# A change to a kernel

A Trainium2 kernel in raw Bass. Each change is traced through the code before it is run; then its result is given, and at the end why.

## The inputs

From the reference program:

~~~python
D_MODEL = 1024
BATCH = 1
SEQ = 512
DEPTH = 2
DEC_BATCH = 8
DEC_SEQ = 8
PAST_LEN = 1024
PAGE_SIZE = 128
MIX_WIDTH = D_MODEL
HEAD_DIM = 64
NSA_HEADS = 8
NSA_KV_HEADS = 2
NSA_GROUP = NSA_HEADS // NSA_KV_HEADS
NSA_WIDTH = NSA_HEADS * HEAD_DIM
KV_WIDTH = NSA_KV_HEADS * HEAD_DIM
CMP_STRIDE = 16
CMP_BLOCK = 2 * CMP_STRIDE
CMP_HIDDEN = 4 * HEAD_DIM
SLC_BLOCK = 64
SLC_TOP_N = 16
WINDOW = 512
SLC_QBLK = 64
WIN_QBLK = 128
FORCED_SCORE = 1.0e4
N_KV_SLOTS = 4
HG_WIDTH = MIX_WIDTH - NSA_WIDTH
HG_HEADS = 4
HG_DK = HG_WIDTH // HG_HEADS
HG_DV = HG_DK
HG_CHUNK = 32
D_FF = 4 * D_MODEL
ROPE_THETA = 10000.0
EPS = 1e-6
PROJ_SIZES = [NSA_WIDTH] + [KV_WIDTH] * 6 + [3 * NSA_HEADS] + [HG_WIDTH] * 4
IN_WIDTH = sum(PROJ_SIZES)
kernel_name = 'nsa_hgrn2_parallel_hybrid_step'
_drawn_inputs = setup_inputs
def setup_inputs(seed: int = 0) -> dict:
    key = jax.random.key(seed)
    ks = jax.random.split(key, 24)
    n_pages = PAST_LEN // PAGE_SIZE
    n_used = DEC_BATCH * n_pages
    n_pool = n_used + n_used // 4
    win_buf = min(WINDOW, PAST_LEN)
    def nrm(k, shape, scale):
        return scale * jax.random.normal(k, shape, jnp.float32)
    def gain(k, shape):
        return 1.0 + nrm(k, shape, 0.02)
    page_table = jax.random.permutation(ks[5], n_pool)[:n_used].reshape(DEC_BATCH, n_pages).astype(jnp.int32)
    return {
        'x_prompt': nrm(ks[0], (BATCH, SEQ, D_MODEL), 1.0),
        'x_sample': nrm(ks[1], (DEC_BATCH, DEC_SEQ, D_MODEL), 1.0),
        'cache_nsa_kv': nrm(ks[2], (DEPTH, n_pool, PAGE_SIZE, N_KV_SLOTS, NSA_KV_HEADS, HEAD_DIM), 1.0),
        'cache_win_kv': nrm(ks[3], (DEPTH, DEC_BATCH, win_buf, 2, NSA_KV_HEADS, HEAD_DIM), 1.0),
        'state_hgrn': nrm(ks[4], (DEPTH, DEC_BATCH, HG_HEADS, HG_DK, HG_DV), 0.5),
        'page_table': page_table,
        'attn_norm_g': gain(ks[6], (DEPTH, D_MODEL)),
        'w_in': nrm(ks[7], (DEPTH, D_MODEL, IN_WIDTH), D_MODEL ** -0.5),
        'q_norm_g': gain(ks[8], (DEPTH, HEAD_DIM)),
        'k_norm_g': gain(ks[9], (DEPTH, 3, HEAD_DIM)),
        'cmp_pos': nrm(ks[10], (DEPTH, 2, CMP_BLOCK, HEAD_DIM), 0.1),
        'cmp_w1': nrm(ks[11], (DEPTH, 2, CMP_BLOCK * HEAD_DIM, CMP_HIDDEN), (CMP_BLOCK * HEAD_DIM) ** -0.5),
        'cmp_b1': nrm(ks[12], (DEPTH, 2, CMP_HIDDEN), 0.01),
        'cmp_w2': nrm(ks[13], (DEPTH, 2, CMP_HIDDEN, HEAD_DIM), CMP_HIDDEN ** -0.5),
        'hg_lb_param': nrm(ks[14], (DEPTH, HG_WIDTH), 0.1),
        'hg_norm_g': gain(ks[15], (DEPTH, HG_DV)),
        'w_out': nrm(ks[16], (DEPTH, MIX_WIDTH, D_MODEL), MIX_WIDTH ** -0.5),
        'mlp_norm_g': gain(ks[17], (DEPTH, D_MODEL)),
        'w_up': nrm(ks[18], (DEPTH, D_MODEL, D_FF), D_MODEL ** -0.5),
        'w_down': nrm(ks[19], (DEPTH, D_FF, D_MODEL), D_FF ** -0.5),
    }
def setup_inputs(seed=0):
    import zlib
    import numpy as np
    out = dict(_drawn_inputs(seed))
    spreads = {}
    factors = {'q_norm_g': 8.0, 'k_norm_g': 3.837, 'cmp_b1': 8.0, 'hg_norm_g': 6.23, 'mlp_norm_g': 3.662}
    for name, (base, spread) in spreads.items():
        noise = np.random.default_rng([zlib.crc32(name.encode()), seed]).standard_normal(out[name].shape)
        drawn = base * np.exp(spread * noise) if base else spread * noise
        out[name] = jnp.asarray(drawn.astype(out[name].dtype))
    for name, factor in factors.items():
        out[name] = (out[name] * factor).astype(out[name].dtype)
    return out
~~~

## The kernel

This version passes the check below. Parts that the changes do not touch are left out, as marked.

~~~python
from contextlib import ExitStack
import numpy as np
import concourse.bass as bass
from concourse import mybir
F32 = mybir.dt.float32
F32R = mybir.dt.float32r
I32 = mybir.dt.int32
U32 = mybir.dt.uint32
ALU = mybir.AluOpType
ACT = mybir.ActivationFunctionType
AX = mybir.AxisListType.X
P = 128
DM = 1024
KC = DM // P
SEQ = 512
NB = 8
DT = 8
NS = NB * DT
N = SEQ + NS
HALF = N // 2
NT = SEQ // P
TT = NT + 1
DEPTH = 2
HD = 64
NH = 8
NKV = 2
# ... lines 27 to 29 left out
NPG = PAST // PAGE
HH = 4
# ... lines 32 to 42 left out
SLOT = 4096
EPS = 1e-6
NEG = -1e30
C_Q, C_KV, C_WIN, C_HQ, C_HF, C_HI, C_HG, C_END = 0, 512, 1024, 1304, 1816, 2328, 2840, 3352
# ... lines 47 to 49 left out
def _constants():
    cols = []
# ... lines 52 to 75 left out
    rows = np.arange(P)
# ... lines 77 to 89 left out
    return np.concatenate(cols, axis=1)
CONSTANTS = _constants()
def rows_of(t):
    return P if t < NT else NS
def build(nc, x_prompt, x_sample, cache_nsa_kv, cache_win_kv, state_hgrn, page_table,
# ... lines 95 to 98 left out
    with ExitStack() as ctx:
        def sb(name, cols, dt=F32):
            return ctx.enter_context(nc.sbuf_tensor(name, [P, cols], dt))
        sems, owned, free = {}, [], []
        def sem(name):
            if name not in sems:
                if not free:
                    owned.append(ctx.enter_context(nc.semaphore(f"{name}_{len(owned)}")))
                    free.append(owned[-1])
                sems[name] = free.pop()
            return sems[name]
        lasting = {}
        def lasting_sem(name):
            if name not in lasting:
                lasting[name] = ctx.enter_context(nc.semaphore(name))
            return lasting[name]
        made = {}
        def step(eng, ins, name):
            made[name] = made.get(name, 0) + 1
            ins.then_inc(sem(name), 1)
            eng.wait_ge(sem(name), made[name])
        cst = sb("cst", CONSTANTS.shape[1])
        pages = ctx.enter_context(nc.sbuf_tensor("pages", [1, NB * NPG], I32))
        XT = sb("XT", KC * N)[:, :].rearrange("p (c n) -> p c n", c=KC)
        OT_ = sb("OT", KC * N)
        OT = OT_[:, :].rearrange("p (c n) -> p c n", c=KC)
        rstd = sb("rstd", N)
        rtok = sb("rtok", TT)[:, :]
        par_all = sb("par_all", DEPTH * 40)[:, :].rearrange("p (l c) -> p l c", l=DEPTH)
        par = sb("par", 40)
        lbt = sb("lbt", 40)
        eps = sb("epsc", 1)[:, 0:1]
        one = sb("onec", 1)[:, 0:1]
        gain = sb("gain", 3 * HD)
        psum = ctx.enter_context(nc.psum_tensor("bank", [P, 8 * 512], F32))
        bank = [psum[:, i * 512:(i + 1) * 512] for i in range(8)]
# ... lines 135 to 141 left out
        def const(name, rows=P):
            o, w = CONST_W[name]
            return cst[0:rows, o:o + w]
        ident, ones, ones64 = const("ident"), const("ones"), const("ones64")
        G_ATTN, G_MLP, G_HG, G_KC, P_B1, P_LBA, P_OM, P_LNOM, P_HB = 0, 8, 16, 17, 18, 22, 26, 30, 34
# ... lines 147 to 150 left out
        GW = 256
        GWX = (C_HQ - C_KV) // 3
        RAW = sb("RAW", 2 * KC * GWX)
# ... lines 154 to 160 left out
        P_LB, NROW = P_LBA, P_LBA + HH
# ... lines 162 to 165 left out
        def granule_of_projection(l, c, w):
            return w_in[l].rearrange("(c p) n -> p c n", p=P)[:, :, c:c + w]
        W0 = RAW[:, 0:KC * GW].rearrange("p (c n) -> p c n", c=KC)
        def w0_part(i):
            return wx_half(i, KC * GW).rearrange("p (c n) -> p c n", c=KC)
        NG1 = 14
        def load_first_projection(sp, l, i):
            sp.dma_start(RAW[:, i * KC * GWX:i * KC * GWX + KC * GW].rearrange("p (c n) -> p c n", c=KC),
                         granule_of_projection(l, (C_HF, C_HQ)[i], GW)).then_inc(lasting_sem(f"p_w_raw{i}"), 16)
        def first_hi(act, l):
            act.wait_ge(lasting_sem("p_w_raw0"), 16 * (l * ((NG1 + 1) // 2) + 1))
            act.activation(w0_part(0), W0, ACT.Copy).then_inc(sem("w0_hi"), 1)
# ... lines 178 to 265 stand in the diff
                    return scope.enter_context(nc.sbuf_tensor(f"{name}{n}_{l}", [P, cols], dt))
                self.name = name
                self.landed, self.transfers = landed, transfers
                self.raw = [RAW[:, i * KC * GWX:(i + 1) * KC * GWX] for i in range(2)]
                self.wh, self.wl = ([wx_half(i, KC * GWX), tile(n, KC * GWX, F32R)]
                                    for i, n in enumerate(("wh1", "wl1")))
                self.ready = ready
                self.ah = tile("ah", KC * N, F32R)[:, :].rearrange("p (c n) -> p c n", c=KC)
                self.al = tile("al", KC * N, F32R)[:, :].rearrange("p (c n) -> p c n", c=KC)
            def granule(self, tiles, i, w):
                return tiles[i % 2][:, 0:KC * w].rearrange("p (c n) -> p c n", c=KC)
        def load_granule(sp, S, i, src):
            if i >= 2 + S.ready:
                sp.wait_ge(sem(S.name + "w_lo"), i - 1 - S.ready)
            sp.dma_start(S.granule(S.raw, i, src.shape[2]), src).then_inc(S.landed[i % 2], 16)
        def split_hi(act, S, i, w, used):
            act.wait_ge(S.landed[i % 2], 16 * S.transfers(i))
# ... lines 283 to 292 stand in the diff
                if operand:
                    pe.wait_ge(sem(operand[0]), operand[1] + 2 * c)
                pe.matmul(out, wh[:, c, cols], ah[:, c, n], start=(c == 0), stop=False)
                pe.matmul(out, wh[:, c, cols], al[:, c, n], start=False, stop=False)
                ins = pe.matmul(out, wl[:, c, cols], ah[:, c, n], start=False, stop=(c == KC - 1))
            return ins
        def keep_warm(pe, out, n):
            pe.matmul(out[:, 0:n], ident, cst[:, 0:n], start=True, stop=True)
        def first_products(pe, banks, S, i, w, done, counts, operand=None):
            wh, wl = S.granule(S.wh, i, w), S.granule(S.wl, i, w)
            ah, al = operand or (S.ah, S.al)
            for c in range(KC):
                apart = c == 0 and counts(0) == 1 and counts(1) == 3
                pe.wait_ge(sem(done), counts(c))
                for u in (0, 2, 1, 3) if apart else range(4):
                    if apart and u == 1:
                        pe.wait_ge(sem(done), 2)
                    out, cols, n = banks[u][:, 0:HALF], slice(u // 2 * P, (u // 2 + 1) * P), halves(u % 2)
                    pe.matmul(out, wh[:, c, cols], ah[:, c, n], start=(c == 0), stop=False)
                    pe.matmul(out, wh[:, c, cols], al[:, c, n], start=False, stop=False)
                    ins = pe.matmul(out, wl[:, c, cols], ah[:, c, n], start=False, stop=(c == KC - 1))
                    if c == KC - 1:
                        ins.then_inc(sem(S.name + "done"), 1)
        def halves(s):
            return slice(s * HALF, (s + 1) * HALF)
        def square(act, name, sq, c):
            if c >= 2:
                act.wait_ge(sem(name + "_added"), max(c - 2, 1))
            act.activation(sq[c % 2], XT[:, c, :], ACT.Square).then_inc(sem(name + "_squared"), 1)
# ... lines 322 to 326 left out
        def gained_hi(act, name, S, g, c):
            act.activation(S.ah[:, c, :], XT[:, c, :], ACT.Copy, scale=col(g + c)).then_inc(sem(name + "_hi"), 1)
        def gained_lo(dve, name, S, g, c):
            dve.wait_ge(sem(name + "_hi"), c + 1)
            dve.scalar_tensor_tensor(S.al[:, c, :], XT[:, c, :], col(g + c), S.ah[:, c, :].bitcast(F32),
                                     ALU.mult, ALU.subtract).then_inc(sem(name + "_out"), 1)
        def by_halves(c):
            return c + 2 if c else 1
        def chunk_parts(c):
            return [halves(0), halves(1)] if c == 0 else [slice(0, N)]
        def norm_products(pe, name):
            pe.wait_ge(sem(name + "_added"), KC - 1)
            for s in range(2):
                ins = pe.matmul(bank[s][:, 0:HALF], ones, rstd[:, halves(s)], start=True, stop=True)
            ins.then_inc(sem(name + "_summed"), 1)
# ... lines 342 to 352 left out
        def clear_semaphores():
            with nc.Block() as block:
                @block.gpsimd
                def _(pool):
                    clear_numbers(pool, owned)
            made.clear()
            sems.clear()
            free[:] = owned
        def retired(names):
# ... lines 362 to 368 stand in the diff
            act.wait_ge(sem("lb_ready"), 1)
            act.activation(lbt[:, 32:40], lbt[:, 32:40], ACT.Ln).then_inc(sem("lb_ln"), 1)
        def bounds(dve):
            step(dve, dve.tensor_tensor(lbt[:, 8:12], lbt[:, 0:4], lbt[:, 4:8], ALU.max), "dve_done")
            step(dve, dve.tensor_tensor(lbt[:, 16:20], lbt[:, 0:4], lbt[:, 8:12], ALU.subtract), "dve_done")
            step(dve, dve.tensor_tensor(lbt[:, 20:24], lbt[:, 4:8], lbt[:, 8:12], ALU.subtract), "lb_centred")
# ... lines 375 to 392 left out
        def layer(l):
            R1_N, R2_N = 18392, 8960
            mix_scope = ExitStack()
            R1 = mix_scope.enter_context(nc.sbuf_tensor(f"R1_{l}", [P, R1_N], F32))
# ... lines 397 to 421 left out
            PB = 6
            def flat(i):
                return G1[i][1] * G1[i][3] // KC
# ... lines 425 to 427 left out
            proj_scope = ExitStack()
            qkr = proj_scope.enter_context(nc.sbuf_tensor(f"qk_{l}", [P, 60], F32))
            xs = hi_tok[:, NT, :].rearrange("p (c n) -> p c n", c=KC)
            q2 = OT_[:, 0:TT * 512]
            k2 = [OT_[:, TT * (512 + b * P):TT * (512 + (b + 1) * P)] for b in range(2)]
            kn = OT_[:, TT * 768:TT * 896]
            rot = [OT_[:, i * TT * HD:(i + 1) * TT * HD] for i in range(2)]
# ... lines 435 to 440 stand in the diff
            def rotate(eng, done, dst, src, ab, t, nh):
                F = HD // 2
                d, x = (y.rearrange("p (h d) -> p h d", d=HD) for y in (dst, src))
                a, b = (y.rearrange("p (h f) -> p h f", f=F) for y in ab)
                c_, s_ = (const(n)[:, t * F:(t + 1) * F].unsqueeze(1).to_broadcast([P, nh, F]) for n in ("cos", "sin"))
                for lo, u, v, op in ((0, 0, F, ALU.subtract), (F, F, 0, ALU.add)):
                    eng.tensor_tensor(a, x[:, :, u:u + F], c_, ALU.mult)
                    step(eng, eng.tensor_tensor(b, x[:, :, v:v + F], s_, ALU.mult), done)
                    step(eng, eng.tensor_tensor(d[:, :, lo:lo + F], a, b, op), done)
            def attn_gain(c):
                return par_all[:, l, G_ATTN + c:G_ATTN + c + 1]
# ... lines 452 to 457 stand in the diff
                        if i < 2:
# ... lines 459 to 464 stand in the diff
                        sp.dma_start(dst, granule_of_projection(l, c, w)[:, k:k + n]).then_inc(S1.landed[i % 2], 16)
# ... lines 466 to 485 stand in the diff
                                        halves(s)).then_inc(sem("p_done"), 1)
                    for i in range(NG1F, NG1):
                        G, half = divmod(i - NG1F, 2)
                        w = G1[i][1]
                        wh, wl, raw = (half_granule(x, i) for x in (S1.wh, S1.wl, S1.raw))
                        m = w // 2
# ... lines 492 to 504 left out
                        for t in range(NT):
# ... lines 506 to 509 left out
                            for c in range(KH):
                                k, tok = half * KH + c, slice(t * P, (t + 1) * P)
                                pe.matmul(out, S1.ah[:, k, tok], wh[:, c, :], start=(k == 0), stop=False)
                                pe.matmul(out, S1.ah[:, k, tok], wl[:, c, :], start=False, stop=False)
                                ins = pe.matmul(out, S1.al[:, k, tok], wh[:, c, :], start=False, stop=(k == KC - 1))
                            if half:
                                ins.then_inc(sem("p_done"), 1)
                        if half == 0:
# ... lines 518 to 529 stand in the diff
                    step(act, act.activation(rtok, rtok, ACT.Exp, scale=-0.5), "act_done")
                    if l == 0:
                        bounds_scalar(act)
                    def next_hi(i):
                        if i + 2 >= NG1:
                            return
                        G, half = divmod(i - NG1F, 2)
# ... lines 537 to 546 left out
                    def keep_tokens(G, x):
# ... lines 548 to 553 left out
                        src = bank[2 + u % PB]
# ... lines 555 to 571 left out
                    def squares(dst, x, G):
                        act.wait_ge(sem("proj_kept"), NF + TT * (G + 1))
                        act.activation(dst.rearrange("p (t c) -> p t c", t=TT), x, ACT.Square).then_inc(sem("qk_squared"), 1)
                    def head_factors(x, n):
                        act.wait_ge(sem("qk_summed"), n)
                        step(act, act.activation(x, x, ACT.Ln, bias=eps, scale=1.0 / HD), "act_done")
                        act.activation(x, x, ACT.Exp, scale=-0.5).then_inc(sem("qk_rstd"), 1)
# ... lines 579 to 590 left out
                    def sigmoids(h):
# ... lines 592 to 594 left out
                        vec, done = sem(f"hg_vec{k}"), sem(f"hg_act{k}")
                        act.wait_ge(vec, 4 * (h // 2) + 1)
                        for t in (t0, t3, t6):
                            act.activation(t, t, ACT.Exp, scale=-1.0).then_inc(done, 1)
                        act.activation(t1, t1, ACT.Exp, scale=-1.0).then_inc(done, 1)
                        for i, t in enumerate((t0, t3, t6)):
                            act.wait_ge(done, n + i + 1)
                            act.activation(t, t, ACT.Ln, bias=one).then_inc(done, 1)
                        act.wait_ge(done, n + 5)
                        act.activation(t2, t0, ACT.Exp, scale=-1.0).then_inc(done, 1)
                    def forget(h):
                        k, n = h % 2, HACT * (h // 2)
                        t0, t2, t3, t6 = tmp[k]
                        vec, done = sem(f"hg_vec{k}"), sem(f"hg_act{k}")
                        act.wait_ge(vec, 4 * (h // 2) + 2)
                        act.activation(t0, t0, ACT.Exp).then_inc(done, 1)
                        act.activation(t3, t3, ACT.Exp).then_inc(done, 1)
                        act.activation(hg[:, h, :], t6, ACT.Exp).then_inc(done, 1)
                        act.wait_ge(done, n + 9)
                        act.activation(t0, t0, ACT.Ln, bias=one).then_inc(done, 1)
                    def decays(h):
                        k = h % 2
                        t0, t2, t3, t6 = tmp[k]
                        vec, done = sem(f"hg_vec{k}"), sem(f"hg_act{k}")
                        act.wait_ge(vec, 4 * (h // 2) + 3)
                        act.activation(t0, t6, ACT.Exp).then_inc(done, 1)
                        act.activation(t2, t6, ACT.Exp, scale=-1.0).then_inc(done, 1)
                        act.activation(kd[:, h, :], kd[:, h, :], ACT.Exp).then_inc(done, 1)
                        act.activation(dec[:, h, :], dec[:, h, :], ACT.Exp).then_inc(done, 1)
# ... lines 624 to 637 left out
                    squares(k2[0], ktok[0], 1)
                    keep_up_to(NF + 2 * (TT + 1) + 1)
                    head_factors(qkr[:, 0:40], 1)
                    head_factors(qkr[:, 40:50], 2)
                    keep_up_to(NF + 3 * (TT + 1))
                    squares(k2[1], ktok[1], 2)
                    head_factors(qkr[:, 50:60], 3)
# ... lines 645 to 655 stand in the diff
                    for x in (kv_tok, win_tok, q_tok):
                        ins = dve.memset(x[NS:P, NT, :], 0.0)
                    ins.then_inc(sem("qk_cleared"), 1)
                    dve.tensor_tensor(xs, XT[:, :, SEQ:N], bc(par[:, G_ATTN:G_ATTN + KC], NS), ALU.mult).then_inc(sem("xs_made"), 1)
                    dve.wait_ge(lasting_sem("const_loaded"), 16)
                    if l == 0:
                        bounds(dve)
# ... lines 663 to 675 left out
                    def logarithms(h):
# ... lines 677 to 684 left out
                        dve.scalar_tensor_tensor(t6, hg[:, h, :], 0.0, t6, ALU.min, ALU.subtract).then_inc(sem(f"hg_vec{k}"), 1)
                        dve.scalar_tensor_tensor(t1, t1, col(P_OM + h), t2, ALU.mult, ALU.mult)
                    def sums(h):
# ... lines 688 to 700 left out
                        dve.tensor_tensor(t4[:, SEQ:N].rearrange("p (c n) -> p c n", n=DT), bc(dec[:, h, 16:24], DT), bs,
                                          ALU.subtract).then_inc(sem(f"hg_vec{k}"), 1)
# ... lines 703 to 822 left out
            raw = [c(2 * 8 * P).rearrange("p (g r c) -> p g r c", g=2, r=8) for c in (cut, cut, cut2, cut2)]
# ... lines 824 to 852 left out
            def load_chunks(sp, i):
                k, u = RU[i]
                dst, landed = raw[i % NRAW], sem(f"raw_loaded{i % NRAW}")
# ... lines 856 to 922 left out
            def split_weights_hi(act, k, q):
# ... lines 924 to 927 left out
                act.activation(W1H[:, :, c], W1R[:, :, c], ACT.Copy).then_inc(sem("w1_hi"), 1)
# ... lines 929 to 933 left out
            with nc.Block() as block:
# ... lines 935 to 938 left out
                def keep_probsT(eng, n, v):
                    w = (AU[n][0] + 1) * P
                    eng.wait_ge(sem(f"probs_turned{v}"), n + 1)
                    if n >= 2:
                        eng.wait_ge(sem("valued"), n - 1)
                    src, dst = bank[4 + v][:, 0:w], probsT[n % 2][:, v * 512:v * 512 + w]
# ... lines 945 to 947 left out
                def _(sp):
# ... lines 949 to 975 left out
                    sp.wait_ge(lasting_sem("pages_loaded"), 16)
                    sp.wait_ge(sem("plain_turned"), TT)
# ... lines 978 to 984 left out
                def _(pe):
# ... lines 986 to 1093 left out
                    def turn_probs(n):
                        t, b, g = AU[n]
                        if n == 0:
                            pe.wait_ge(sem("plain_kept"), TT)
# ... lines 1098 to 1122 left out
                    def turn(u):
# ... lines 1124 to 1134 left out
                        ins.then_inc(sem("turned"), 1)
# ... lines 1136 to 1189 left out
                def _(act):
                    def keep_kd(t):
# ... lines 1192 to 1194 left out
                        act.activation(kdt, bank[1].rearrange("p (h e) -> p h e", h=HH), ACT.Copy).then_inc(sem("hg_kd_kept"), 1)
# ... lines 1196 to 1226 left out
                    act.activation(gate, win_tok[:, :, 256:WINW], ACT.Exp, scale=-1.0).then_inc(sem("gate_exp"), 1)
                    norm_samples()
                    keep_outputs(2)
                    for u, (k, t) in enumerate(TURNS):
                        act.wait_ge(sem("turned"), u + 1)
# ... lines 1232 to 1374 left out
                def _(pool):
                    clear_numbers(pool, over)
                    for h in range(HH):
                        pool.tensor_tensor(VmS[:, h], hi_tok[0:NS, NT, h * P:(h + 1) * P].unsqueeze(1).to_broadcast([NS, 4, P]),
                                           bc(const("batch", NS), P), ALU.mult).then_inc(sem("hg_apart"), 1)
                    for t in range(TT):
                        rotate(pool, "pool_done", QR[:, t], q_tok[:, t], (rot_a, rot_b), t, NH)
                    pool.wait_ge(sem("gate_made"), 1)
                    for n in range(NA):
                        t, b, g = AU[n]
                        w = (t + 1) * P
                        pool.wait_ge(sem("rsum_inverted"), n + 1)
                        for v in range(NKV):
                            x = probs[n % 4][:, v * 512:v * 512 + w]
                            c = 3 * (v * NG + g) + 1 + b
                            pool.tensor_scalar(x, x, rinv[:, 2 * n + v:2 * n + v + 1], gate[:, t, c:c + 1], ALU.mult, ALU.mult
                                               ).then_inc(sem("probs_scaled"), 1)
                        if n in APART:
                            rows_apart(pool, entries(0)[APART.index(n)])
# ... lines 1394 to 1490 left out
            with nc.Block() as block:
                @block.sync
                def _(sp):
                    for i in range(NRAW, len(RU)):
                        sp.wait_ge(sem("raw_apart"), RAW_DONE[i - NRAW])
                        load_chunks(sp, i)
                        if i == NRAW:
                            for q in range(4):
                                sp.wait_ge(sem("w1_lo"), q + 1)
                                sp.dma_start(RAW[:, 0:SLOT].rearrange("p (c n) -> p c n", c=16)[:, q::4],
                                             cmp_w1[bass.ds(l, 1), 1].rearrange("o (c p) n -> p (o c) n", p=P)[:, q::4]
                                             ).then_inc(sem("w1_loaded"), 16)
                    sp.wait_ge(sem("w1_v_lo"), 4)
                    load_past(sp, 1)
                    sp.wait_ge(sem("raw_apart"), RAW_DONE[7])
                    load_past(sp, 0)
                    sp.wait_ge(sem("raw_apart"), RAW_DONE[9])
                    sp.wait_ge(sem("c_scored"), 2)
                    sp.wait_ge(sem("qd_made"), 1)
                    load_past(sp, 2)
                    load_past(sp, 3)
                @block.gpsimd
                def _(pool):
                    for g in range(NCQ):
                        for e in entries(g + 1) if g + 1 < NCQ else ():
                            rows_apart(pool, e)
                        if 13 <= g < 17:
                            c = slice(g - 13, None, 4)
                            pool.wait_ge(sem("w1_hi"), 4 + g - 12)
                            pool.tensor_tensor(W1L[:, :, c], W1R[:, :, c], W1H[:, :, c].bitcast(F32), ALU.subtract
                                               ).then_inc(sem("w1_v_lo"), 1)
                @block.tensor
                def _(pe):
# ... lines 1524 to 1532 left out
                    def hidden(g):
# ... lines 1534 to 1540 left out
                        for jj in range(2):
                            c = q + 4 * jj
                            for s in range(2):
                                o = jj * n + s
                                xh, xl = FTH[g % NQ][:, o:o + n], FTL[g % NQ][:, o:o + n]
                                first, last = q == 0 and jj == 0 and s == 0, q == 3 and jj == 1 and s == 1
                                for h in range(2):
                                    out, cols = hidden_bank(w, h), slice(h * P, (h + 1) * P)
# ... lines 1549 to 1839 left out
            PT = cut(14 * P).rearrange("p (j r) -> p j r", j=14)
            NSLC = PAST + NS
            KEY_BANKS = (1, 6, 7, 0)
            def load_out_granule(sp, dst, g, landed):
                cols = slice(g * GW, (g + 1) * GW)
# ... lines 1845 to 1852 left out
            with nc.Block() as block:
                @block.sync
                def _(sp):
                    load_past(sp, 4)
                    sp.wait_ge(sem("s_valued"), 1)
                    load_past(sp, 5)
                    load_past(sp, 6)
                    sp.wait_ge(sem("b_valued"), 1)
                    load_past(sp, 7)
                    for g in range(2):
                        load_out_granule(sp, RAW[:, g * KC * GWX:g * KC * GWX + KC * GW].rearrange("p (c n) -> p c n", c=KC), g,
                                         sem(f"m_w_raw{g}"))
                @block.gpsimd
                def _(pool):
                    pool.wait_ge(sem("out_hi"), 1)
                    pool.tensor_tensor(w0_part(1), W0, w0_part(0).bitcast(F32), ALU.subtract)
# ... lines 1869 to 1972 left out
                def _(act):
# ... lines 1974 to 1988 left out
                    for a in range(NP_):
# ... lines 1990 to 2000 left out
                        for i in range(4):
                            act.wait_ge(sem("p_turned"), 4 * a + i + 1)
                            src = probs_bank(a, i).rearrange("p (j r) -> p j r", j=4)
                            src, dst = (src, PT[:, 4 * i:4 * i + 4]) if i < 3 else (src[0:NS, 0:2], PT[0:NS, 12:14])
# ... lines 2005 to 2088 left out
            UH, UL = (mlp_scope.enter_context(nc.sbuf_tensor(n, [P, KC * N], F32R))[:, :].rearrange("p (c n) -> p c n", c=KC)
# ... lines 2090 to 2106 left out
            with nc.Block() as block:
                @block.sync
                def _(sp):
                    for i, (kind, q, g) in enumerate(G7):
                        cols = slice(g * GW, (g + 1) * GW)
# ... lines 2112 to 2117 left out
                        if kind == "up":
                            src = w_up[bass.ds(l, 1)].rearrange("o (c p) n -> p (o c) n", p=P)[
                                :, :, q * FQ + g * GW:q * FQ + (g + 1) * GW]
                        else:
                            src = w_down[bass.ds(l, 1)].rearrange("o (c p) n -> p (o c) n", p=P)[:, KC * q:KC * (q + 1), cols]
# ... lines 2123 to 2136 left out
                def _(pool):
                    for i in range(1, len(G7)):
                        split_lo(pool, S7, i, GW)
                    if l + 1 < DEPTH:
                        first_lo(pool, slice(0, KC))
                @block.tensor
                def _(pe):
# ... lines 2144 to 2154 left out
                    for u, (kind, q, m, s, i) in enumerate(U7):
# ... lines 2156 to 2165 left out
                        first = kind == "down" and m == 0 and s == 0
# ... lines 2167 to 2169 left out
                        ah, al = (S7.ah, S7.al) if kind == "up" else (UH, UL)
# ... lines 2171 to 2295 left out
~~~

## The check

Each version is built for the chip and then run in the instruction-level simulator with its race detector on. The run must end, and the outputs must be finite and agree with the reference within bounds. A version can fail by a data race, a semaphore race, a deadlock, NaN or inf, wrong values, a read of memory that it has not written, or a refusal by the build. The simulator fills memory that was never written with NaN and refuses most reads of bytes that still belong to an earlier tile.

## Change 1, to the kernel above

~~~diff
--- before.py
+++ after.py
@@ -178,88 +178,141 @@
         def first_lo(eng, chunks):
             eng.wait_ge(sem("w0_hi"), 1)
             eng.tensor_tensor(w0_part(1)[:, chunks], W0[:, chunks], w0_part(0)[:, chunks].bitcast(F32), ALU.subtract)
-        setup_scope = ExitStack()
-        xin = [setup_scope.enter_context(nc.sbuf_tensor(f"xin{i}", [P, SLOT], F32)) for i in range(2)]
         rows = OT_[0:DEPTH * NROW, 0:P]
         def x_columns(u):
             t = u // 2
             return XT[:, u % 2 * 4:u % 2 * 4 + 4, t * P:(t + 1) * P]
         def exp_ln_tables(act):
             act.preload_act_table_set("natural_log_exp_and_others")
-        with nc.Block() as block:
-            @block.sync
-            def _(sp):
-                sp.dma_start(cst[:, 0:2 * P], constants[:, 0:2 * P]).then_inc(sem("ident_loaded"), 16)
-                for t in range(NT):
-                    sp.dma_start(xin[0][:, t * DM:(t + 1) * DM], x_prompt[0, t * P:(t + 1) * P, :]).then_inc(sem(f"x_loaded{t}"), 16)
-                sp.dma_start(xin[1][0:NS, 0:DM], x_sample.rearrange("b t c -> (b t) c")).then_inc(sem(f"x_loaded{NT}"), 16)
-                load_first_projection(sp, 0, 0)
-                sp.dma_start(cst[:, 2 * P:], constants[:, 2 * P:]).then_inc(lasting_sem("const_loaded"), 16)
-                load_first_projection(sp, 0, 1)
-                sp.dma_start(pages[:, :], page_table.rearrange("(o a) b -> o (a b)", o=1)).then_inc(lasting_sem("pages_loaded"), 16)
-            @block.scalar
-            def _(act):
-                exp_ln_tables(act)
-                for l in range(DEPTH):
-                    r = l * NROW
-                    for src, w, c0 in ((attn_norm_g[l].rearrange("(c p) -> c p", p=P), KC, G_ATTN),
-                                       (mlp_norm_g[l].rearrange("(c p) -> c p", p=P), KC, G_MLP),
-                                       (hg_norm_g[l].rearrange("(c p) -> c p", p=P), 1, G_HG),
-                                       (cmp_b1[l].rearrange("k (c p) -> (k c) p", p=P), 4, P_B1),
-                                       (hg_lb_param[l].rearrange("(c p) -> c p", p=P), HH, P_LB)):
-                        act.dma_start(rows[r + c0:r + c0 + w, :], src).then_inc(sem("rows_loaded"), 16)
-                    for kv in range(NKV):
-                        act.dma_start(rows[r + G_KC:r + G_KC + 1, kv * HD:(kv + 1) * HD], k_norm_g[l, 0:1, :]
-                                      ).then_inc(sem("rows_loaded"), 16)
-                for u in range(4, 8):
-                    act.wait_ge(sem("x_turned"), u + 1)
-                    act.activation(x_columns(u), bank[u % 4].rearrange("p (c n) -> p c n", c=4), ACT.Copy)
-                first_hi(act, 0)
-            @block.gpsimd
-            def _(pool):
-                first_lo(pool, slice(5, KC))
-            @block.tensor
-            def _(pe):
-                pe.wait_ge(sem("ident_loaded"), 16)
-                def turn_x(t):
-                    pe.wait_ge(sem(f"x_loaded{t}"), 16)
-                    for u in (2 * t, 2 * t + 1):
-                        if u >= 4:
-                            pe.wait_ge(sem("x_kept"), u - 3)
-                        for c in range(4):
-                            ins = pe.transpose(bank[u % 4][:, c * P:(c + 1) * P],
-                                               xin[0][:, t * DM + (u % 2 * 4 + c) * P:t * DM + (u % 2 * 4 + c + 1) * P], ident)
-                        ins.then_inc(sem("x_turned"), 1)
-                turn_x(0)
-                turn_x(1)
-                turn_x(2)
-                turn_x(3)
-                pe.wait_ge(sem(f"x_loaded{NT}"), 16)
-                for c in range(KC):
-                    ins = pe.transpose(bank[4][:, c * NS:(c + 1) * NS], xin[1][0:NS, c * P:(c + 1) * P], ident[0:NS, 0:NS])
+        W0_PARTS = (slice(0, KC // 2), slice(KC // 2, KC))
+        X_BANKS = (0, 1, 6, 7)
+        HALF_CHUNKS = [(c, s) for s in range(2) for c in range(KC)]
+        def begin_loads(sp, xin):
+            def x_tile(t):
+                sp.dma_start(xin[0][:, t * DM:(t + 1) * DM], x_prompt[0, t * P:(t + 1) * P, :]).then_inc(sem(f"x_loaded{t}"), 16)
+            sp.dma_start(cst[:, 0:2 * P], constants[:, 0:2 * P]).then_inc(sem("ident_loaded"), 16)
+            x_tile(0)
+            x_tile(1)
+            first = granule_of_projection(0, C_HF, GW)
+            sp.dma_start(W0[:, W0_PARTS[0]], first[:, W0_PARTS[0]]).then_inc(sem("w0_part_loaded"), 16)
+            x_tile(2)
+            sp.dma_start(W0[:, W0_PARTS[1]], first[:, W0_PARTS[1]]).then_inc(lasting_sem("p_w_raw0"), 16)
+            x_tile(3)
+            sp.dma_start(xin[1], x_sample.rearrange("b t c -> (b t) c")).then_inc(sem(f"x_loaded{NT}"), 16)
+            load_first_projection(sp, 0, 1)
+            sp.dma_start(cst[:, 2 * P:], constants[:, 2 * P:]).then_inc(lasting_sem("const_loaded"), 16)
+            sp.dma_start(pages[:, :], page_table.rearrange("(o a) b -> o (a b)", o=1)).then_inc(lasting_sem("pages_loaded"), 16)
+        def load_rows(act):
+            for l in range(DEPTH):
+                r = l * NROW
+                for src, w, c0 in ((attn_norm_g[l].rearrange("(c p) -> c p", p=P), KC, G_ATTN),
+                                   (mlp_norm_g[l].rearrange("(c p) -> c p", p=P), KC, G_MLP),
+                                   (hg_norm_g[l].rearrange("(c p) -> c p", p=P), 1, G_HG),
+                                   (cmp_b1[l].rearrange("k (c p) -> (k c) p", p=P), 4, P_B1),
+                                   (hg_lb_param[l].rearrange("(c p) -> c p", p=P), HH, P_LB)):
+                    act.dma_start(rows[r + c0:r + c0 + w, :], src).then_inc(sem("rows_loaded"), 16)
+                for kv in range(NKV):
+                    act.dma_start(rows[r + G_KC:r + G_KC + 1, kv * HD:(kv + 1) * HD], k_norm_g[l, 0:1, :]
+                                  ).then_inc(sem("rows_loaded"), 16)
+        def turn_x(pe, xin, t):
+            pe.wait_ge(sem(f"x_loaded{t}"), 16)
+            for u in (2 * t, 2 * t + 1):
+                if u >= 4:
+                    pe.wait_ge(sem("x_kept"), u - 3)
+                for c in range(4):
+                    ins = pe.transpose(bank[X_BANKS[u % 4]][:, c * P:(c + 1) * P],
+                                       xin[0][:, t * DM + (u % 2 * 4 + c) * P:t * DM + (u % 2 * 4 + c + 1) * P], ident)
                 ins.then_inc(sem("x_turned"), 1)
-                pe.wait_ge(sem("rows_loaded"), 16 * 7 * DEPTH)
-                pe.transpose(bank[5][:, 0:DEPTH * NROW], rows, ident[0:DEPTH * NROW, 0:DEPTH * NROW]
-                             ).then_inc(sem("rows_turned"), 1)
-            @block.vector
-            def _(dve):
-                dve.memset(eps, EPS)
-                dve.memset(one, 1.0)
-                dve.memset(par_all[:, :, P_HB:40], 0.0).then_inc(sem("cleared"), 1)
-                for u in range(4):
-                    dve.wait_ge(sem("x_turned"), u + 1)
-                    dve.tensor_copy(x_columns(u), bank[u % 4].rearrange("p (c n) -> p c n", c=4)).then_inc(sem("x_kept"), 1)
-                dve.wait_ge(sem("x_turned"), 2 * NT + 1)
-                dve.tensor_copy(XT[:, :, SEQ:N], bank[4][:, :].rearrange("p (c n) -> p c n", c=KC))
-                dve.wait_ge(sem("rows_turned"), 1)
-                turned = bank[5][:, 0:DEPTH * NROW].rearrange("p (l c) -> p l c", l=DEPTH)
-                dve.tensor_copy(par_all[:, :, 0:P_LB], turned[:, :, 0:P_LB])
-                dve.tensor_copy(lbt[:, 0:8].rearrange("p (l c) -> p l c", l=DEPTH), turned[:, :, P_LB:NROW])
-                dve.memset(par_all[:, 0, P_LBA:P_LBA + 4], NEG)
-                dve.memset(par_all[:, 0, P_OM:P_OM + 4], 1.0)
-                dve.memset(par_all[:, 0, P_LNOM:P_LNOM + 4], 0.0)
-                first_lo(dve, slice(0, 5))
-        setup_scope.close()
+        def turn_x_samples(pe, xin):
+            pe.wait_ge(sem(f"x_loaded{NT}"), 16)
+            for c in range(KC):
+                ins = pe.transpose(bank[3][:, c * NS:(c + 1) * NS], xin[1][:, c * P:(c + 1) * P], ident[0:NS, 0:NS])
+            ins.then_inc(sem("x_turned"), 1)
+        def turn_rows(pe):
+            pe.wait_ge(sem("rows_loaded"), 16 * 7 * DEPTH)
+            pe.transpose(bank[5][:, 0:DEPTH * NROW], rows, ident[0:DEPTH * NROW, 0:DEPTH * NROW]
+                         ).then_inc(sem("rows_turned"), 1)
+        def begin_products(pe, S, xin):
+            pe.wait_ge(sem("ident_loaded"), 16)
+            turn_x(pe, xin, 0)
+            turn_x(pe, xin, 1)
+            turn_rows(pe)
+            turn_x(pe, xin, 2)
+            wh, wl = S.granule(S.wh, 0, GW), S.granule(S.wl, 0, GW)
+            for k, (c, s) in enumerate(HALF_CHUNKS):
+                if s == 0 and c % (KC // 2) == 0:
+                    pe.wait_ge(sem("w0_first_lo"), c // (KC // 2) + 1)
+                pe.wait_ge(sem("n1_out"), k + 1)
+                for u in (s, 2 + s):
+                    out, cols, n = bank[2 + u][:, 0:HALF], slice(u // 2 * P, (u // 2 + 1) * P), slice(s * HALF, (s + 1) * HALF)
+                    pe.matmul(out, wh[:, c, cols], S.ah[:, c, n], start=(c == 0), stop=False)
+                    pe.matmul(out, wh[:, c, cols], S.al[:, c, n], start=False, stop=False)
+                    ins = pe.matmul(out, wl[:, c, cols], S.ah[:, c, n], start=False, stop=(c == KC - 1))
+                    if c == KC - 1 and u != 2:
+                        ins.then_inc(sem(S.name + "done"), 2 if u == 3 else 1)
+                if k == 0:
+                    turn_x(pe, xin, 3)
+                if k == 1:
+                    turn_x_samples(pe, xin)
+        def first_part_hi(act, i):
+            if i:
+                act.wait_ge(lasting_sem("p_w_raw0"), 16)
+            else:
+                act.wait_ge(sem("w0_part_loaded"), 16)
+            act.activation(w0_part(0)[:, W0_PARTS[i]], W0[:, W0_PARTS[i]], ACT.Copy).then_inc(sem("w0_first_hi"), 1)
+        def first_part_lo(dve, i):
+            dve.wait_ge(sem("w0_first_hi"), i + 1)
+            dve.tensor_tensor(w0_part(1)[:, W0_PARTS[i]], W0[:, W0_PARTS[i]], w0_part(0)[:, W0_PARTS[i]].bitcast(F32), ALU.subtract
+                              ).then_inc(sem("w0_first_lo"), 1)
+        def begin_scalar(act, S):
+            exp_ln_tables(act)
+            load_rows(act)
+            first_part_hi(act, 0)
+            def keep_x(u):
+                act.wait_ge(sem("x_turned"), u + 1)
+                act.activation(x_columns(u), bank[X_BANKS[u % 4]].rearrange("p (c n) -> p c n", c=4), ACT.Copy
+                               ).then_inc(sem("x_kept_too"), 1)
+            keep_x(4)
+            keep_x(5)
+            act.wait_ge(sem("x_kept"), 4)
+            act.wait_ge(sem("par_made"), 1)
+            act.wait_ge(sem("x_kept_too"), 2)
+            for k, (c, s) in enumerate(HALF_CHUNKS):
+                if k == 2:
+                    first_part_hi(act, 1)
+                if k == KC:
+                    keep_x(6)
+                    keep_x(7)
+                    act.wait_ge(sem("x_kept_too"), 4)
+                    act.wait_ge(sem("xs_kept"), 1)
+                n = slice(s * HALF, (s + 1) * HALF)
+                act.activation(S.ah[:, c, n], XT[:, c, n], ACT.Copy, scale=par_all[:, 0, G_ATTN + c:G_ATTN + c + 1]
+                               ).then_inc(sem("n1_hi"), 1)
+        def begin_vector(dve, S):
+            dve.memset(eps, EPS)
+            dve.memset(one, 1.0)
+            dve.memset(par_all[:, :, P_HB:40], 0.0)
+            for u in range(4):
+                dve.wait_ge(sem("x_turned"), u + 1)
+                dve.tensor_copy(x_columns(u), bank[X_BANKS[u]].rearrange("p (c n) -> p c n", c=4)).then_inc(sem("x_kept"), 1)
+            dve.wait_ge(sem("rows_turned"), 1)
+            turned = bank[5][:, 0:DEPTH * NROW].rearrange("p (l c) -> p l c", l=DEPTH)
+            dve.tensor_copy(lbt[:, 0:8].rearrange("p (l c) -> p l c", l=DEPTH), turned[:, :, P_LB:NROW])
+            dve.memset(par_all[:, 0, P_LBA:P_LBA + 4], NEG)
+            dve.memset(par_all[:, 0, P_OM:P_OM + 4], 1.0)
+            dve.memset(par_all[:, 0, P_LNOM:P_LNOM + 4], 0.0)
+            step(dve, dve.tensor_copy(par_all[:, :, 0:P_LB], turned[:, :, 0:P_LB]), "par_made")
+            first_part_lo(dve, 0)
+            for k, (c, s) in enumerate(HALF_CHUNKS):
+                if k == 3:
+                    first_part_lo(dve, 1)
+                if k == 5:
+                    dve.wait_ge(sem("x_turned"), 2 * NT + 1)
+                    dve.tensor_copy(XT[:, :, SEQ:N], bank[3].rearrange("p (c n) -> p c n", c=KC)).then_inc(sem("xs_kept"), 1)
+                n = slice(s * HALF, (s + 1) * HALF)
+                dve.wait_ge(sem("n1_hi"), k + 1)
+                dve.scalar_tensor_tensor(S.al[:, c, n], XT[:, c, n], par_all[:, 0, G_ATTN + c:G_ATTN + c + 1],
+                                         S.ah[:, c, n].bitcast(F32), ALU.mult, ALU.subtract).then_inc(sem("n1_out"), 1)
         class Split:
             def __init__(self, scope, name, l, landed, transfers, ready):
                 def tile(n, cols, dt):
@@ -283,10 +336,10 @@
             if i >= 2:
                 act.wait_ge(sem(S.name + "done"), used)
             act.activation(S.granule(S.wh, i, w), S.granule(S.raw, i, w), ACT.Copy).then_inc(sem(S.name + "w_hi"), 1)
-        def split_lo(eng, S, i, w):
+        def split_lo(eng, S, i, w, k=slice(0, KC), done=None):
             eng.wait_ge(sem(S.name + "w_hi"), i + 1 - S.ready)
-            eng.tensor_tensor(S.granule(S.wl, i, w), S.granule(S.raw, i, w), S.granule(S.wh, i, w).bitcast(F32), ALU.subtract
-                              ).then_inc(sem(S.name + "w_lo"), 1)
+            eng.tensor_tensor(S.granule(S.wl, i, w)[:, k], S.granule(S.raw, i, w)[:, k], S.granule(S.wh, i, w)[:, k].bitcast(F32),
+                              ALU.subtract).then_inc(sem(done or S.name + "w_lo"), 1)
         def feature_product(pe, out, S, i, w, cols, ah, al, n, operand=None):
             wh, wl = S.granule(S.wh, i, w), S.granule(S.wl, i, w)
             for c in range(KC):
@@ -362,7 +415,6 @@
             for n in names:
                 made.pop(n, None)
             return [sems.pop(n) for n in names]
-        clear_semaphores()
         def bounds_scalar(act):
             act.wait_ge(sem("lb_centred"), 1)
             act.activation(lbt[:, 16:24], lbt[:, 16:24], ACT.Exp).then_inc(sem("lb_exp"), 1)
@@ -435,6 +487,7 @@
             S1 = Split(proj_scope, "p_", l, [lasting_sem(f"p_w_raw{i}") for i in range(2)],
                        lambda i: l * len(G1[i % 2::2]) + i // 2 + 1, 1)
             assert len(G1) == NG1
+            xin = [R1[:, 0:SLOT], R1[0:NS, SLOT:SLOT + DM]]
             def factors_of_head(r, g):
                 n = r.shape[1]
                 return bc(r, HD), gain[:, g * HD:(g + 1) * HD].unsqueeze(1).to_broadcast([P, n, HD])
@@ -452,6 +505,8 @@
             with nc.Block() as block:
                 @block.sync
                 def _(sp):
+                    if l == 0:
+                        begin_loads(sp, xin)
                     for i, g in enumerate((q_norm_g[bass.ds(l, 1)], k_norm_g[bass.ds(l, 1), 1], k_norm_g[bass.ds(l, 1), 2])):
                         sp.dma_start(gain[:, i * HD:(i + 1) * HD], g.to_broadcast([P, HD])).then_inc(sem("gain_loaded"), 16)
                     for i, (c, w, k, n) in enumerate(G1):
@@ -459,6 +514,8 @@
                             continue
                         if i >= 3:
                             sp.wait_ge(sem("p_w_lo"), i - 2)
+                        if i == 3 and l == 0:
+                            sp.wait_ge(sem("w1_first_lo"), 1)
                         if i - 2 >= NG1F:
                             sp.wait_ge(sem("p_s_read"), i - 2 - NG1F + 1)
                         dst = S1.granule(S1.raw, i, w) if n == KC else half_granule(S1.raw, i)
@@ -466,20 +523,30 @@
                 @block.gpsimd
                 def _(pool):
                     for i in range(1, NG1):
-                        split_lo(pool, S1, i, flat(i))
+                        split_lo(pool, S1, i, flat(i), slice(KC - 3, KC) if l == 0 and i == 1 else slice(0, KC))
                 @block.tensor
                 def _(pe):
-                    first_products(pe, bank[2:6], S1, 0, GW, "n1_out", by_halves)
-                    pe.wait_ge(sem("n1_added"), KC - 1)
-                    for t in range(NT):
-                        pe.matmul(bank[0][:, HALF + t:HALF + t + 1], rstd[:, t * P:(t + 1) * P], ones[:, 0:1], start=True, stop=True)
-                    for v in range(2):
-                        pe.matmul(bank[0][v * NS:(v + 1) * NS, HALF + NT:HALF + TT], rstd[:, SEQ:N], ones[:, 0:1], start=True,
-                                  stop=True)
-                    norm_products(pe, "n1")
+                    def sum_features():
+                        pe.wait_ge(sem("n1_added"), KC - 1)
+                        for t in range(NT):
+                            pe.matmul(bank[0][:, HALF + t:HALF + t + 1], rstd[:, t * P:(t + 1) * P], ones[:, 0:1], start=True,
+                                      stop=True)
+                        for v in range(2):
+                            pe.matmul(bank[0][v * NS:(v + 1) * NS, HALF + NT:HALF + TT], rstd[:, SEQ:N], ones[:, 0:1], start=True,
+                                      stop=True)
+                        norm_products(pe, "n1")
+                    if l == 0:
+                        begin_products(pe, S1, xin)
+                    else:
+                        first_products(pe, bank[2:6], S1, 0, GW, "n1_out", by_halves)
+                        sum_features()
                     for u in range(4, NF):
                         i, m, s = u // 4, u // 2 % 2, u % 2
+                        if u == 5 and l == 0:
+                            sum_features()
                         pe.wait_ge(sem("p_w_lo"), i)
+                        if u == 4 and l == 0:
+                            pe.wait_ge(sem("w1_first_lo"), 1)
                         if u >= PB:
                             pe.wait_ge(sem("proj_kept"), u - PB + 1)
                         feature_product(pe, bank[2 + u % PB][:, 0:HALF], S1, i, GW, slice(m * P, (m + 1) * P), S1.ah, S1.al,
@@ -518,12 +585,17 @@
                             ins.then_inc(sem("p_half"), 1)
                 @block.scalar
                 def _(act):
-                    for c in range(KC):
-                        for n in chunk_parts(c):
-                            act.activation(S1.ah[:, c, n], XT[:, c, n], ACT.Copy, scale=attn_gain(c)).then_inc(sem("n1_hi"), 1)
+                    if l == 0:
+                        begin_scalar(act, S1)
+                        split_hi(act, S1, 1, flat(1), 0)
+                    else:
+                        for c in range(KC):
+                            for n in chunk_parts(c):
+                                act.activation(S1.ah[:, c, n], XT[:, c, n], ACT.Copy, scale=attn_gain(c)).then_inc(sem("n1_hi"), 1)
                     for c in range(KC):
                         square(act, "n1", sq1, c)
-                    split_hi(act, S1, 1, flat(1), 0)
+                    if l:
+                        split_hi(act, S1, 1, flat(1), 0)
                     norm_logs(act, "n1")
                     act.activation(rstd[:, :], rstd[:, :], ACT.Exp, scale=-0.5).then_inc(sem("n1_rstd"), 1)
                     step(act, act.activation(rtok, bank[0][:, HALF:HALF + TT], ACT.Ln, bias=eps, scale=1.0 / DM), "act_done")
@@ -645,11 +717,15 @@
                     keep_up_to(NF + 4 * (TT + 1))
                 @block.vector
                 def _(dve):
-                    for c in range(KC):
-                        for s, n in enumerate(chunk_parts(c)):
-                            dve.wait_ge(sem("n1_hi"), by_halves(c) + s)
-                            dve.scalar_tensor_tensor(S1.al[:, c, n], XT[:, c, n], attn_gain(c), S1.ah[:, c, n].bitcast(F32),
-                                                     ALU.mult, ALU.subtract).then_inc(sem("n1_out"), 1)
+                    if l == 0:
+                        begin_vector(dve, S1)
+                        split_lo(dve, S1, 1, flat(1), slice(0, KC - 3), "w1_first_lo")
+                    else:
+                        for c in range(KC):
+                            for s, n in enumerate(chunk_parts(c)):
+                                dve.wait_ge(sem("n1_hi"), by_halves(c) + s)
+                                dve.scalar_tensor_tensor(S1.al[:, c, n], XT[:, c, n], attn_gain(c), S1.ah[:, c, n].bitcast(F32),
+                                                         ALU.mult, ALU.subtract).then_inc(sem("n1_out"), 1)
                     step(dve, dve.tensor_copy(par[:, :], par_all[:, l, :]), "dve_done")
                     for c in range(1, KC):
                         add_square(dve, "n1", sq1, c)
~~~

### Trace

1. The hunks in order.
- Setup hunk: removes the setup `nc.Block()` and its scope. Adds `begin_loads`, `load_rows`, `turn_x`, `begin_products`, `begin_scalar`, `begin_vector`. They touch `RAW`, the `wx_half` tiles, XT, `rows`, banks 0-7, and semaphores `x_loaded*`, `x_turned`, `x_kept`, `x_kept_too`, `par_made`, `xs_kept`, `w0_part_loaded`, `w0_first_hi/lo`, `p_w_raw0`.
- `split_lo`: gains a chunk slice and a semaphore name.
- `clear_semaphores()` after setup is removed.
- `xin` becomes views of R1: columns 0:4096, and rows 0:64 of columns 4096:5120.
- Sync: `begin_loads` at l == 0, and one extra wait at i == 3.
- GpSimd: granule 1 covers chunks 5..7 at l == 0.
- Tensor: `begin_products`, a later `sum_features`, a wait on `w1_first_lo`.
- Scalar and Vector: the l == 0 branches.

2. Turning x. `X_BANKS = (0, 1, 6, 7)`. PE turns u=0..3 into banks 0, 1, 6, 7. Units 4 and 5 go to banks 0 and 1 after `x_kept` 1 and 2; units 6 and 7 go to banks 6 and 7 after 3 and 4. DVE increments `x_kept` four times, so every wait is reachable. The samples go to bank 3 and the rows to bank 5. Products use bank 2+u: for s=0, banks 2 and 4; for s=1, banks 3 and 5. Could an s=1 product overwrite bank 3 while DVE copies from it? Its first product is k=8, behind `n1_out` 9. DVE gives that only after `n1_hi` 9, and ACT reaches that activation after `act.wait_ge(sem("xs_kept"), 1)`. Bank 5 is covered by `par_made`, which follows the copies from it in DVE's stream and is itself on the last copy. The earlier `lbt` copy from bank 5 was issued before it on a strict FIFO queue, so the increment on the later copy covers it too. Closed.

3. Columns. HALF is 288, so s=0 needs x tiles 0, 1 and part of 2. ACT waits `x_kept` 4 and `x_kept_too` 2 before k=0, covering u=0..5. At k=8 it keeps 6 and 7, waits `x_kept_too` 4 and `xs_kept` 1, covering all 576 columns. DVE follows by `n1_hi` k+1. These waits supply the data for both engines.

4. Is there a cycle? PE after `turn_x(2)` waits `w0_first_lo` 1. DVE gives it after `par_made` and `w0_first_hi` 1; ACT gives the latter before `keep_x(4)`. At k=4 PE waits `w0_first_lo` 2; ACT makes its input at k=2 and DVE the difference at k=3. DVE k=5 waits `x_turned` 9, which PE gives after k=1. ACT k=8 waits `x_turned` 7 and 8, issued by PE after k=0. All are produced by earlier work; no cycle.

5. Completion counts in the products. For s=0 at c=7, u=0 adds 1 and u=2 adds none. For s=1, u=1 adds 1 and u=3 adds 2. The values are 1, 2, 4, and the total matches the four products. The skipped u=2 stands before u=1 in PE order, and the Trainium skill's TensorE page states that matmuls complete in program order. So value 2 does not run ahead of u=2; value 4 follows u=3.

6. `xin` in R1. Can the later memsets of `kv_tok`, `win_tok`, `q_tok` hit unread x? DVE has waited `x_turned` 9 in `begin_vector`, and the last transpose gives 9. ACT's later writes come after `xs_kept`. The sample view has 64 rows and 1024 columns, matching the DMA and transposes. `rows` sits in OT and is read by the transpose behind `rows_turned`, before later OT users that follow `par_made`. No fault there from the printed lines.

7. The weight buffer. `W0 = RAW[:, 0:KC * GW]`, which is 2048 columns from column 0. `begin_loads` issues two DMAs into it:
`sp.dma_start(W0[:, W0_PARTS[0]], ...)` with `w0_part_loaded`, and `sp.dma_start(W0[:, W0_PARTS[1]], ...)` with `p_w_raw0`.
Readers are `first_part_hi` and `first_part_lo`, which read W0 parts 0 and 1. The last reader is the DVE `first_part_lo(dve, 1)` at k=3, announcing `w0_first_lo` 2. The next writer of these bytes is granule 2, since `S.raw[i % 2]` with i=2 is RAW from column 0. What holds that writer?

8. The sync loop by hand at l=0. `begin_loads` contains only `dma_start` calls and no wait. Three gain loads follow, also without a wait. Then the loop over G1: i=0 and i=1 meet `if i < 2:` and continue. For i=2, `if i >= 3:` is false; `if i == 3 and l == 0:` is false; `if i - 2 >= NG1F:` is false, since i - 2 is 0 and NF = 4 granule products begin at granule 0. So SP issues `sp.dma_start(dst, granule_of_projection(...))` into raw[0] at once. The hunk numbers leave only original line 458, `if i < 2:`, between the two printed pieces, so no wait hides there.

9. Did something else order it? In the old code the setup block ended before this loop, and both `first_hi(act, 0)` and the two `first_lo` parts were inside it; the block boundary put granule 2's DMA after every W0 read. The change moves both loads and readers into the same block. No SP wait on `w0_first_lo` or `w0_first_hi` exists. At i=3 SP waits `p_w_lo` 1 and `w1_first_lo` 1, but those protect raw[1], and they come after the i=2 transfer.

10. Could the DMA queue order it? The Trainium skill's DMA page says two DMAs through one queue are not ordered in their writes, and that a completion semaphore is the only ordering. So granule 2's write is unordered against both W0 loads (write after write), and against the reads by `first_part_hi` and `first_part_lo`. The readers start late: the second part is read at k=2 and k=3, after transposes, row loads and `par_made`, while SP has run ahead. The split can then hold granule 2's weights in place of granule 0's.

11. A second effect. `p_w_raw0` now has two transfers in flight: W0 part 1 and granule 2, 16 each. `act.wait_ge(lasting_sem("p_w_raw0"), 16)` can be met by a mixture of their partial increments. That is also a semaphore race, with the same cause. Granule 1 is sound: its load at `p_w_raw1` is alone until i=3, which waits for both parts of its low split, chunks 0..4 on DVE and 5..7 on GpSimd.

12. Weighing. The transposes, banks, counts and XT halves hold. The i=2 load into RAW's first half is unprotected on every schedule. The memory conflict starts when SP issues granule 2, with W0's own loads perhaps still in flight and its first reader on another engine. The shared count on `p_w_raw0` is a second fault, met at ACT's k=2 wait, after the W0 conflict can already be seen. The forecast is a data race on `RAW[:, 0:2048]`, with the semaphore race as the nearest alternative.

Verdict before the run: it fails with a data race (chance of passing: 4 in 100).

### Result

The version failed with a data race.

~~~text
RaceCondition: Single-core race (core 0)
WRITE(RAW) without proper synchronization with prior op WRITE(RAW) that updates w0_part_loaded_3 to 16, but this WRITE only waited on w0_part_loaded_3 >= 0. Both are SDMA packets (numbered per (queue, engine) ring, over the whole run, in the order their producers registered them): prior is packets on HWDGE queue of SP (qSPDynamicHW) engines 0,1,2,3,4,5,6,7,8,9,10,11,12,13,14,15 (#3 on engine 0); current is packets on HWDGE queue of SP (qSPDynamicHW) engines 0,1,2,3,4,5,6,7,8,9,10,11,12,13,14,15 (#14 on engine 0): same ring (engine 0), but no packet from #3 up to (not including) #14 carries DMB [cut]
Prior Instruction I-55 :  SP DMACopy out=[dt.float32@RAW_set:[[4224, 128], [256, 4], [1, 256]]] in=[dt.float32@in_w_in_set+1816:[[3352, 128], [429056, 4], [1, 256]]] queue=qSPDynamicHW mode=Copy oob_is_err=True cce_op=AluOpType.bypass single_packet=False ant_dge_precooked=True  update:S[w0_part_loaded_3]+=16
Current Instruction I-66 :  SP DMACopy out=[dt.float32@RAW_set:[[4224, 128], [256, 8], [1, 256]]] in=[dt.float32@in_w_in_set+2840:[[3352, 128], [429056, 8], [1, 256]]] queue=qSPDynamicHW mode=Copy oob_is_err=True cce_op=AluOpType.bypass single_packet=False ant_dge_precooked=True  update:S[p_w_raw0]+=16
~~~

## Trying a fix

Steps 8 to 10 found this. I-55 is the first `W0` load (`w0_part_loaded`, four chunks from column 1816, `C_HF`); I-66 is granule 2 (column 2840, `C_HG`) on `p_w_raw0`. The message is cut after DMB. SP needs `w0_first_lo` 2 before I-66, which also separates the two `p_w_raw0` transfers.

~~~diff
--- before.py
+++ after.py
@@ -515,4 +515,6 @@
                         if i >= 3:
                             sp.wait_ge(sem("p_w_lo"), i - 2)
+                        if i == 2 and l == 0:
+                            sp.wait_ge(sem("w0_first_lo"), 2)
                         if i == 3 and l == 0:
                             sp.wait_ge(sem("w1_first_lo"), 1)
~~~

DVE reaches `w0_first_lo` 2 only after both low parts were read, and each followed an ACT read that waited for its load. So granule 2 follows both landings, all four reads and ACT's wait for 16 on `p_w_raw0`. No cycle arises: every load needed up to DVE's k=3 is issued earlier by SP. The remaining risk is a second fault in left-out users of R1 or OT, or in the increment by 2; a pass is more likely. Chance of passing: 77 in 100.

The patched version passed the check.

The run confirms that waiting for `w0_first_lo` 2 at i = 2 closes the reported race and that no deadlock, count fault or wrong value follows in the simulator; the patched version was not run on a chip. It cures the fault. One sentence of the try is inexact: not every load that DVE needs up to k=3 is issued by SP, since `par_made` also needs the `rows` loads, which ACT issues in `load_rows`. ACT issues them before its first semaphore wait, so there is still no cycle. The load needs the whole of `W0` free, so the wait adds no order beyond what the reload requires. It gives up only the unsafe overlap of granule 2's load with the splits, at l == 0.

## Why change 1 failed

A reload of a shared buffer has to be ordered after the earlier writes into it and after its last readers. The message states the first half, and the Trainium skill's DMA page gives the rule behind it: transfers on one queue are not ordered in their writes, and only the completed semaphore orders them. Before the change, ACT's wait for `p_w_raw0` in `first_hi` and the end of the setup block together supplied both halves. On a chip (not run) granule 2 could replace granule 0's weights before they are split, so harm is possible.

The trace in hindsight. The forecast was right. Step 8 decided it, by running SP's loop to i = 2; step 10 named the write-after-write pair that was reported. One wording in step 8 is false: "NF = 4". The loop `for u in range(4, NF)` would then be empty, while the change acts at `u == 5`, so NF is above 5. The closing of the `NG1F` test rests on a left-out value; the message, showing no protecting wait, bears it out. Step 6's claim about "later OT users" rests on left-out lines. The second fault, in step 11, is absent from the patched version: the increment of granule 2 on `p_w_raw0` is now ordered after ACT's wait for 16, which makes this uncounted increment safe. The pass also supports the bank and deadlock closings in steps 2 and 4, for the simulator only.

To carry over. When work from an earlier block is merged into a later one, walk each load loop from its first trip and check that every reload of a shared buffer is ordered, by a direct wait or through other waits, after the landing of the earlier loads into it and after all their readers, because the block boundary, together with the waits inside the earlier block, had supplied that order. Issuing both loads on the same DMA queue does not replace it.
